# A change to a kernel

A Trainium2 kernel in Tile. Each change is traced through the code before it is run; then its result is given, and at the end why.

## The inputs

From the reference program:

~~~python
D_MODEL = 1024
BATCH = 1
SEQ = 2048
DEPTH = 1
N_META = 16
D_MIX = D_MODEL
GLA_HEADS = 4
GLA_DK = D_MIX // 4 // GLA_HEADS
GLA_DV = D_MIX // 2 // GLA_HEADS
GLA_RANK = 16
GLA_TAU = 16.0
GLA_CHUNK = 64
GLA_PAD = GLA_CHUNK - N_META
SWA_HEADS = 8
SWA_KV_HEADS = 2
SWA_GROUP = SWA_HEADS // SWA_KV_HEADS
SWA_HD = D_MIX // 2 // SWA_HEADS
SWA_WINDOW = 128
SWA_BLOCK = 128
ROPE_DIM = SWA_HD // 4
ROPE_THETA = 500000.0
D_FF = 4 * D_MODEL
EPS = 1e-5
IN_SIZES = (GLA_HEADS * GLA_DK,
            GLA_HEADS * GLA_DK,
            GLA_HEADS * GLA_DV,
            GLA_HEADS * GLA_DV,
            GLA_RANK,
            SWA_HEADS * SWA_HD,
            SWA_KV_HEADS * SWA_HD,
            SWA_KV_HEADS * SWA_HD)
D_IN = sum(IN_SIZES)
kernel_name = "hybrid_gla_swa_sink_meta_layer"
_drawn_inputs = setup_inputs
def setup_inputs(seed: int = 0) -> dict:
    key = jax.random.key(seed)
    ks = jax.random.split(key, 14)
    f32 = jnp.float32
    nrm = lambda k, shape, s: jax.random.normal(k, shape, f32) * s
    return {
        "x": nrm(ks[0], (BATCH, SEQ, D_MODEL), 1.0),
        "meta_tokens": nrm(ks[1], (N_META, D_MODEL), 1.0),
        "norm_mix_w": 1.0 + nrm(ks[2], (DEPTH, D_MODEL), 0.02),
        "w_in": nrm(ks[3], (DEPTH, D_MODEL, D_IN), D_MODEL ** -0.5),
        "w_gate_up": nrm(ks[4], (DEPTH, GLA_RANK, GLA_HEADS * GLA_DK), GLA_RANK ** -0.5),
        "b_gate": nrm(ks[5], (DEPTH, GLA_HEADS * GLA_DK), 0.1),
        "gla_norm_w": 1.0 + nrm(ks[6], (DEPTH, GLA_DV), 0.02),
        "sinks": nrm(ks[7], (DEPTH, SWA_HEADS), 1.0),
        "w_out": nrm(ks[8], (DEPTH, D_MIX, D_MODEL), D_MIX ** -0.5),
        "norm_ff_w": 1.0 + nrm(ks[9], (DEPTH, D_MODEL), 0.02),
        "w_ff1": nrm(ks[10], (DEPTH, D_MODEL, D_FF), D_MODEL ** -0.5),
        "w_ff2": nrm(ks[11], (DEPTH, D_FF, D_MODEL), D_FF ** -0.5),
        "final_norm_w": 1.0 + nrm(ks[12], (D_MODEL,), 0.02),
    }
def setup_inputs(seed=0):
    import zlib
    import numpy as np
    out = dict(_drawn_inputs(seed))
    spreads = {}
    factors = {'norm_mix_w': 3.112,
     'b_gate': 2.82,
     'gla_norm_w': 6.356,
     'sinks': 64.0,
     'norm_ff_w': 10.108,
     'final_norm_w': 8.265}
    for name, (base, spread) in spreads.items():
        noise = np.random.default_rng([zlib.crc32(name.encode()), seed]).standard_normal(out[name].shape)
        drawn = base * np.exp(spread * noise) if base else spread * noise
        out[name] = __import__('jax').numpy.asarray(drawn.astype(out[name].dtype))
    for name, factor in factors.items():
        out[name] = (out[name] * factor).astype(out[name].dtype)
    return out
~~~

## The kernel

This version passes the check below. Parts that the changes do not touch are left out, as marked.

~~~python
# ... lines 1 to 4 stand in the diff
from concourse import mybir
F32 = mybir.dt.float32
F32R = mybir.dt.float32r
U8 = mybir.dt.uint8
U32 = mybir.dt.uint32
AF = mybir.ActivationFunctionType
ALU = mybir.AluOpType
PSUM = bass.MemoryType.PSUM
DRAM = bass.MemoryType.DRAM
P = 128
D = 1024
L = 2048
KT = 8
NM = 16
NB = 512
TB = L // NB
# ... lines 21 to 24 left out
VH = 328
LEVELS = (64, 32, 16, 8, 4, 2, 1)
JOINT = 24
PLAIN = 32 - JOINT
GROUPS = [list(range(0, 8))] + ([list(range(8, PLAIN))] if PLAIN > 8 else [])
HALF_WAY = 3
# ... lines 31 to 36 stand in the diff
    def __init__(self, tc, a, out):
        self.tc, self.nc, self.a, self.out = tc, tc.nc, a, out
    def consts(self, cp):
# ... lines 40 to 42 left out
        self.nmix, self.nff, self.nfin = t[:, 0:8], t[:, 8:16], t[:, 16:24]
        self.sinks, self.hsel, self.gn, self.hmask = t[:, 24:32], t[:, 32:34], t[:, 34:35], t[:, 35:39]
        self.ones = cp.tile([P, P], F32, name="ones", tag="ones")
        nc.vector.memset(self.ones, 1.0)
# ... lines 47 to 50 left out
        ps = self.px.tile([P, NB], F32, name="warm", tag="sx")
        for _ in range(n):
# ... lines 53 to 74 left out
    def sumsq_add(self, src, acc, kt, n=NB, parts=P, fast=False):
        nc = self.nc
        if kt == 0:
            nc.scalar.activation(acc, src, AF.Square)
            return
        s = self.np_.tile([P, NB], F32, name="sq", tag="sq", bufs=3)[:parts, :n]
        nc.scalar.activation(s, src, AF.Square)
        (nc.vector if fast else nc.gpsimd).tensor_tensor(acc, acc, s, ALU.add)
    def rstd_bc(self, acc, n=NB, last=None):
        nc = self.nc
        ps = self.px.tile([P, NB], F32, name="psn", tag="sx")[:, :n]
        nc.tensor.matmul(ps, lhsT=self.ones, rhs=acc, start=True, stop=last is None)
        if last is not None:
            nc.tensor.matmul(ps, lhsT=self.ones, rhs=last, start=False, stop=True)
        return self.rsqrt_of(ps, n)
    def rsqrt_of(self, ps, n=NB):
        rb = self.np_.tile([P, NB], F32, name="rb", tag="rb", bufs=3)[:, :n]
        self.normed = self.rsqrt(self.np_, ps, n, 1.0 / D, rb), self.exped
        return rb
# ... lines 94 to 96 left out
        ps = self.px.tile([P, NB], F32, name="psn", tag="sx")[:n, :m]
        for j, acc in enumerate(accs):
            nc.tensor.matmul(ps[:, j : j + 1], lhsT=acc, rhs=self.ones[:, :1], start=True, stop=True)
        self.rsqrt(self.np_, ps, m, 1.0 / D, out, parts=n)
    def split_w(self, src, n=1024, key=None):
        nc, wp = self.nc, self.wp
        raw = wp.tile([P, 1024], F32, name="raw", tag="raw")[:, :n]
# ... lines 104 to 107 left out
        wh = wp.tile([P, 1024], F32R, name="wh", tag="wh")[:, :n]
        wl = wp.tile([P, 1024], F32R, name="wl", tag="wl")[:, :n]
# ... lines 110 to 112 left out
        if key not in self.low_at:
            nc.vector.tensor_tensor(wl, raw, wh.bitcast(F32), ALU.subtract)
            if key:
                at = self.low_at[key] = len(self.low_at)
                nc.sync.dma_start(out=self.lows[at, :, :n], in_=wl.bitcast(F32))
        return wh, wl
    def unit(self, name, dt=F32R, pool=None):
        pool = pool or self.ap_
        return pool.tile([P, 1024], dt, name=name, tag=pool.name)
# ... lines 122 to 124 left out
    def halves(self, name, dt, keep=None):
        rest = []
        def half():
            if not rest:
                t = self.unit(name, dt)
                if keep is not None:
                    keep.append(t)
                rest.extend((t[:, :NB], t[:, NB:]))
            return rest.pop(0)
        return half
# ... lines 135 to 139 left out
    def mm3(self, ps, wh, wl, ah, al, first, last, skip=False):
        nc = self.nc
        nc.tensor.matmul(ps, lhsT=wh, rhs=ah, start=first, stop=False, skip_group_check=skip)
        nc.tensor.matmul(ps, lhsT=wl, rhs=ah, start=False, stop=False, skip_group_check=skip)
        nc.tensor.matmul(ps, lhsT=wh, rhs=al, start=False, stop=last, skip_group_check=skip)
    def product(self, w, act, nk=KT, k0=0, n=NB, pool=None):
        wh, wl = w
        pool, tag = pool or (self.pd, "d")
        ps = pool.tile([P, NB], F32, name="psd", tag=tag)[:, :n]
# ... lines 149 to 193 left out
    def in_prep(self, blk, between=()):
        nc, a = self.nc, self.a
        acc = self.np_.tile([P, NB], F32, name="acc", tag="acc", bufs=2)
# ... lines 197 to 211 left out
        ps = self.pd.tile([P, NB], F32, name="psd", tag="d")[:, :48]
# ... lines 213 to 224 left out
        st = sp.tile([P, NB], F32, name="st", tag="st", bufs=3)
# ... lines 226 to 246 left out
            pt = self.px.tile([P, NB], F32, name="psn", tag="sx")
# ... lines 248 to 254 left out
        u, accs, rb, ws, xs = [[], []], [], [], [], {}
# ... lines 256 to 264 left out
            t = wp.tile([P, 768], F32, name="raw", tag="w0", bufs=4)
# ... lines 266 to 269 left out
            h = wp.tile([P, 768], F32R, name="wh", tag="h0", bufs=5)[:, :n]
            l = wp.tile([P, 768], F32R, name="wl", tag="l0", bufs=5)[:, :n]
# ... lines 272 to 283 left out
                accs.append(self.np_.tile([P, NB], F32, name="acc", tag="acc", bufs=2))
# ... lines 285 to 289 left out
        raw = {}
# ... lines 291 to 297 left out
        raw[1, 1] = load_w(2, 4)
# ... lines 299 to 303 left out
        raw[1] = raw[1, 1]
# ... lines 305 to 342 left out
    def in_proj(self, hf, sp, pools=None):
        nc, a = self.nc, self.a
        u, rb, accs, cs = [], [], [], []
# ... lines 346 to 390 left out
                    st = sp.tile([P, NB], F32, name="st", tag="st", bufs=3)[:, :VH]
# ... lines 392 to 396 left out
        first, last = range(F_Q, F_Q + 3), range(NFEAT - 3, NFEAT)
# ... lines 398 to 495 left out
        for _ in cover:
            pass
        later = [lambda f=f, v=v: f(v) for f in (rest(7, "12"), fourth, rest(5, "11")) for v in range(2)]
# ... lines 499 to 516 left out
        wh, wl = (self.wp.tile([P, 1024], F32R, name=n, tag=n)[:, : 2 * VH] for n in ("wh", "wl"))
# ... lines 518 to 586 left out
        def store(tok, ch, ps, other=None):
            st = sp.tile([P, NB], F32, name="st", tag="st", bufs=3)[:, :VH]
            if other is None:
                nc.scalar.activation(st, ps, AF.Copy, scale=rt[:, tok : tok + 1])
            else:
                STT(st, ps, rt[:, tok : tok + 1], other, ALU.mult, ALU.add)
            nc.sync.dma_start(out=self.vals[tok, :, ch * VH : (ch + 1) * VH], in_=st)
        order = [(p, i) for p in (1, 2, 6, 7, 4, 5, 3) for i in range(2)]
        at = 2
        def ahead(n):
            nonlocal at
            while at < min(n, len(order)):
                prepare(*order[at])
                at += 1
# ... lines 601 to 604 left out
        one, two, three = {}, {}, {}
# ... lines 606 to 663 left out
        wh = self.wp.tile([P, 1024], F32R, name="wh", tag="wh")
        wl = self.wp.tile([P, 1024], F32R, name="wl", tag="wl")
# ... lines 666 to 680 left out
        lo, up = slice(0, NB), slice(NB, 1024)
# ... lines 682 to 773 left out
        lo, up = slice(0, 64), slice(64, P)
# ... lines 775 to 780 left out
        h1 = kr[up, 2, cols].bitcast(F32)
# ... lines 782 to 792 left out
        blk, j = b // 4, b % 4
# ... lines 794 to 804 left out
        lo, up = slice(0, 64), slice(64, P)
# ... lines 806 to 828 left out
        for _ in range(START):
# ... lines 830 to 885 left out
        st = sp.tile([P, 8, 4], F32, name="sst", tag="sst", bufs=2)
# ... lines 887 to 895 left out
        hs = slice(4 * kv, 4 * kv + 4)
# ... lines 897 to 954 left out
        lo, up = slice(0, 64), slice(64, P)
# ... lines 956 to 986 left out
        ps = self.pd.tile([P, NB], F32, name="lr", tag="d")
# ... lines 988 to 995 left out
        ps = self.gpsum("z")
# ... lines 997 to 1004 left out
        at, n = 0, 512
# ... lines 1006 to 1025 left out
        ps = self.gpsum("kT")
# ... lines 1027 to 1033 left out
        ps = self.gpsum("kv")
# ... lines 1035 to 1049 left out
        wh = gp.tile([P, 256], F32R, name="wgh", tag="kT", bufs=1)
# ... lines 1051 to 1054 left out
        front, last = self.gla_front(gp, self.gla_gates(0, gp)), L // 256 - 1
# ... lines 1056 to 1071 left out
        for _ in gates:
# ... lines 1073 to 1099 left out
        for _ in outs:
# ... lines 1101 to 1115 left out
        for _ in gates:
# ... lines 1117 to 1125 left out
        ps = self.gpsum("lv")
# ... lines 1127 to 1172 left out
        ps = self.pd.tile([P, NB], F32, name="dg", tag="d")
# ... lines 1174 to 1223 left out
    def gla_out(self, b, gp, AT, qB, kT, v, eB):
# ... lines 1225 to 1232 left out
        st = gp.tile([P, 2, 4], F32, name="gst", tag="gst")
# ... lines 1234 to 1247 left out
        ps = self.outer(kT, v, P)
# ... lines 1249 to 1259 left out
        rf = r.rearrange("p a b -> p (a b)")
# ... lines 1261 to 1272 left out
    def load_mix(self, blks, mx, pool=None):
        nc = self.nc
        for i, blk in enumerate(blks):
# ... lines 1276 to 1278 left out
                t = self.wp.tile([P, 1024], F32, name="mx", tag="raw")
# ... lines 1280 to 1288 left out
    def start_mix(self, blks, pool=None):
        mx = []
        return self.load_mix(blks, mx, pool), mx
    def out_proj(self, blk, mx, halloc, acc, after=None, ws=()):
        nc, a = self.nc, self.a
        hs = []
        for m in range(KT):
            w = ws[m] if m < len(ws) else self.split_w(a["wo"][m].rearrange("p k c -> p (k c)"), key=("wo", m))
            h = halloc()
            nc.sync.dma_start(out=h, in_=a["x"][blk, :, m, :])
            ps = yield from self.product(w, lambda k: mx[k])
            nc.vector.tensor_tensor(h, h, ps, ALU.add)
            self.sumsq_add(h, acc, m, fast=True)
            hs.append(h)
            if after:
                after(m, h)
            yield
        return hs
    def acc_tile(self):
        return self.np_.tile([P, NB], F32, name="acc", tag="acc", bufs=2)
    def trunk(self, blk, ahead_of, hid_unit, last):
        nc, a = self.nc, self.a
        ahead, mx = self.ahead or self.start_mix([blk])
        for _ in ahead:
            pass
        self.ahead = None
        acc = self.acc_tile()
        units = []
        def keep(m, h):
            nc.sync.dma_start(out=self.hmid[blk, :, m, :], in_=h)
        hs = yield from self.out_proj(blk, mx[0], self.halves("h", F32, units), acc, keep)
        f = []
        for m in range(KT):
            f.append(self.pair("f"))
# ... lines 1323 to 1336 stand in the diff
                self.rms.append(rb[0])
            r = self.np_.tile([P, NB], F32, name="fr", tag="sq", bufs=3)
            nc.vector.scalar_tensor_tensor(r, ps, 0.0, rb[0], ALU.max, ALU.mult)
            nc.scalar.activation(r, r, AF.Square)
            t = hid_unit(ff)
            h, l = t[:, :NB], t[:, NB:]
            nc.scalar.activation(h, r, AF.Copy)
            nc.vector.tensor_tensor(l, r, h.bitcast(F32), ALU.subtract)
            if last and ff in groups[0]:
                nc.sync.dma_start(out=self.held[ff], in_=t.bitcast(F32))
# ... lines 1347 to 1359 stand in the diff
            for m in range(KT):
                w = self.split_w(lambda t: self.w2_load(t, group, m), len(group) * P, ("w2", g, m))
                ps = yield from self.product(w, lambda k: hid[group[k]], len(group))
                nc.vector.tensor_tensor(hs[m], hs[m], ps, ALU.add)
                if g == len(groups) - 1:
                    if m % 2:
                        nc.sync.dma_start(out=self.hpart[blk, :, m - 1 : m + 1, :], in_=two(units[m // 2]))
                    if not last and m >= 2:
# ... lines 1368 to 1375 stand in the diff
        for g, group in enumerate(groups):
            until = group[-1] + 2 if g < len(groups) - 1 else group[-1] + 1
            while done < until:
                yield from up(done)
# ... lines 1380 to 1402 stand in the diff
        wl = self.wp.tile([P, 1024], F32R, name="wl", tag="wl")
        nc.scalar.activation(wh, src, AF.Copy)
        return (wh, wl), lambda: nc.vector.tensor_tensor(wl, src, wh.bitcast(F32), ALU.subtract)
    def w2_load(self, t, group, m):
        at = 0
        while at < len(group):
            k = group[at] % 8
            n = min(8 - k, len(group) - at)
            src = self.a["w2"][group[at] // 8, m, :, k : k + n, :].rearrange("p k c -> p (k c)")
# ... lines 1412 to 1429 stand in the diff
            self.nc.sync.dma_start(out=u.bitcast(F32), in_=self.held[len(hid)])
            hid.append((u[:, :NB], u[:, NB:]))
    def normed_tile(self, t, u, rb):
        for k in range(2):
            h = t[:, k * NB : (k + 1) * NB]
            m = 2 * u + k
            self.nc.vector.scalar_tensor_tensor(h, h, self.nff[:, m : m + 1], rb, ALU.mult, ALU.mult)
    def stage(self, blks, ax, hb, pq, spots):
        nc = self.nc
        ops = {n: [] for n in range(1, 8)}
        hu = [[], []]
        st = dict(blks=blks, ax=ax, hb=hb, pq=pq, ops=ops, hu=hu, rb=[])
        def op_hi(n, src):
            h, l = self.unit("oh", F32R, spots[n].pop(0)), self.unit("ol", F32R, spots[n].pop(0))
            nc.scalar.activation(h, src, AF.Copy)
            for c in (slice(0, NB), slice(NB, 1024)):
                ops[n].append((h[:, c], l[:, c]))
            return lambda: nc.vector.tensor_tensor(l, src, h.bitcast(F32), ALU.subtract)
        def normed(j, u):
            self.normed_tile(hu[j][u], u, st["rb"][j])
# ... lines 1450 to 1509 stand in the diff
            self.w2_load(raw, GROUPS[0], m)
        else:
            self.nc.sync.dma_start(out=raw, in_=self.a["wo"][m].rearrange("p k c -> p (k c)"))
    def cov_low(self, st, m):
        wl = st.setdefault("cov_wl", {})[m] = self.wp.tile([P, 1024], F32R, name="wl", tag="wl")
        if m > 1:
            at = self.low_at[("w2", 0, m) if st["tail"] else ("wo", m)]
            self.nc.sync.dma_start(out=wl.bitcast(F32), in_=self.lows[at])
        return wl
    def cov_split(self, st, m):
        nc = self.nc
        wh = self.wp.tile([P, 1024], F32R, name="wh", tag="wh")
        wl = st.get("cov_wl", {}).pop(m, None) or self.cov_low(st, m)
        st["cov_wl"].pop(m, None)
        raw = st["cov_raw"].pop(m)
        nc.scalar.activation(wh, raw, AF.Copy)
# ... lines 1526 to 1572 stand in the diff
        nc, a = self.nc, self.a
        tail, blks, ax, hb, pq = (st[n] for n in ("tail", "blks", "ax", "hb", "pq"))
        hu, rb, ops, op_hi, normed = (st[n] for n in ("hu", "rb", "ops", "op_hi", "normed"))
# ... lines 1576 to 1581 stand in the diff
        def raw_tile(name):
            return self.wp.tile([P, 1024], F32, name=name, tag="raw")
        def w_load(j, i):
# ... lines 1585 to 1588 left out
        def hi_a(j):
            w, W[j]["lo_a"] = w_hi(W[j]["r0"])
# ... lines 1591 to 1612 left out
        lows = {}
        def hi(n, u, src):
            lows[n, u] = op_hi(n, src)
        b11, b21, b12, b22 = hu[0][:2], hu[0][2:], hu[1][:2], hu[1][2:]
        t1 = [None, None]
# ... lines 1618 to 1620 left out
        def sum_2(u):
            TT(b11[u], b22[u], t1[u], ALU.subtract)
            hi(6, u, b11[u])
        def sum_3(u):
            TT(b12[u], b22[u], b12[u], ALU.subtract)
        def sum_4(u):
            TT(b21[u], b21[u], b11[u], ALU.subtract)
        add_up = lambda: (sums(0), sum_d(0))
        now = 0
        chain = [
            (1.23, 0, lambda: sum_1(0)),
            (1.23, 0, lambda: sum_2(0)),
            (1.23, 0, lambda: sum_1(1)),
# ... lines 1634 to 1647 stand in the diff
            (0, 0, lambda: hi_b(0)),
            (1.23, 6, lambda: W[0]["lo_b"]()),
            (0, 0, lambda: hi(7, 0, b12[0]), 16),
            (0, 0, lambda: hi(7, 1, b12[1])),
            (0, 0, lambda: hi_c(0)),
            (1.23, 7, lambda: lows[7, 0]()),
            (1.23, 5, lambda: W[0]["lo_c"]()),
            (1.23, 7, lambda: lows[7, 1]()),
            (0, 0, lambda: hi_d(0), 17),
            (0, 0, lambda: hi(4, 0, b21[0])),
            (0.69, 8, lambda: W[0]["lo_d"]()),
            (0, 0, lambda: hi(4, 1, b21[1]), 18),
            (1.23, 4, lambda: lows[4, 0]()),
            (1.23, 4, lambda: lows[4, 1]()),
            (0, 0, lambda: hi(3, 0, b22[0]), 19),
            (0, 0, lambda: hi(3, 1, b22[1])),
# ... lines 1664 to 1677 stand in the diff
            budget += us
            while chain and budget >= chain[0][0] and (len(chain[0]) < 4 or now >= chain[0][3]):
                cost, _, fn = chain.pop(0)[:3]
                budget -= cost
                fn()
# ... lines 1683 to 1698 stand in the diff
            if i % 2 == 0:
                if i // 2 + 1 < 8:
                    self.cov_split(st, i // 2 + 1)
                if i // 2 + 2 < 8 and i // 2 + 2 not in st["cov_raw"]:
# ... lines 1703 to 1752 stand in the diff
                c = slice(k * P, (k + 1) * P)
                self.mm3(ps, wh[:, c], wl[:, c], h, l, first and k == 0, k == 3, True)
# ... lines 1755 to 1757 left out
        def bank(i):
            pool, tag = ((self.pd, "d"), (pq, "q"))[i]
# ... lines 1760 to 1775 left out
        def close_2(o):
            TT(o["u2"], o["c11"], o["t5"], ALU.add)
            o["t4"], _ = self.pair("t4", F32)
            TT(o["t4"], o["s"], o["u2"], ALU.subtract)
        if tail:
            W2 = Second(self, ax, hb, pq, ((0, 1, 2, 3), (4, 5, 6)), 0, 0, hops, (self.hres[0], self.hres[1]))
            W2.add_last()
# ... lines 1783 to 1790 stand in the diff
            mids = old is not None and old["j"] < full
            for slot, (n, b) in enumerate(((1, "b0"), (6, "b1"), (2, "b0"), (5, "b2"), (7, "b1"), (4, "b3"), (3, "b2"))):
                if n in (5, 4):
                    o[b] = bank(n == 4)
                todo = plan[min(j, 1)][slot] if nxt else ""
# ... lines 1796 to 1798 left out
                if mids and slot == 2:
                    to_ops(old, ((0, "c00"), (1, "s"), (2, "c11")))
                if mids and slot == 3:
# ... lines 1802 to 1855 left out
                if slot == 5:
# ... lines 1857 to 1859 left out
                if "c" in todo:
                    hi_c(j + 1)
# ... lines 1862 to 1869 stand in the diff
        close_0(old)
        W2.prepare_lo(1)
        while later:
            later.pop(0)()
        if not tail:
            to_ops(old, ((1, "s"), (2, "c11")))
            W2.job(0, lambda: (close_1(old), to_ops(old, ((4, "t5"), (6, "t3")))), front=True)
# ... lines 1877 to 1886 stand in the diff
    def last_down(self, blks, hs, units, hid, ws, rest, pq):
        nc = self.nc
        pools = ((self.pd, "d"), (pq, "q"))
        def final(nb, c, acc, sq=None):
            n = c.stop - c.start
            rf = self.rstd_bc(acc[:, c], n, sq)
            yield
            for m in (0, 1, 4, 5):
                h = units[nb][m % 2][m // 4].rearrange("p (two c) -> p two c", two=2)[:, :, c]
                o = self.unit("o", F32).rearrange("p (k c) -> p k c", k=1024 // n)[:, :2, :]
                nc.vector.tensor_tensor(o, h, rf.unsqueeze(1).to_broadcast([P, 2, n]), ALU.mult)
# ... lines 1898 to 1900 left out
        for nb, c in [(0, slice(0, NB)), (1, slice(0, 256)), (1, slice(256, NB))]:
            n = c.stop - c.start
            tail = nb == 1 and c.stop == NB
# ... lines 1904 to 1939 left out
        for _ in todo:
            pass
    def drive(self, dense, until=lambda: False):
        for _ in dense:
            self.mix_stage()
            if until():
                return
    def mix_stage(self):
        for s in list(self.streams):
            if next(s, self) is self:
# ... lines 1950 to 1953 left out
    def run(self):
        tc, nc = self.tc, self.nc
        nc.scalar.preload_act_table_set("natural_log_exp_and_others")
# ... lines 1957 to 1963 stand in the diff
        self.half_way = False
        with (
            tc.tile_pool(name="scratch", bufs=1, space=DRAM) as dr,
            tc.tile_pool(name="const", bufs=1) as cp,
            tc.tile_pool(name="norm", bufs=1) as self.np_,
            tc.tile_pool(name="wts", bufs=3) as self.wp,
            tc.tile_pool(name="acts", bufs=16) as self.ap_,
            contextlib.ExitStack() as rest,
            tc.tile_pool(name="pd", bufs=3, space=PSUM) as self.pd,
            tc.tile_pool(name="px", bufs=2, space=PSUM) as self.px,
        ):
            self.feat = dr.tile([TB, P, NFEAT, NB], F32, name="feat", tag="feat")
            self.vals = dr.tile([L // P, P, VC], F32, name="vals", tag="vals")
            self.mix = dr.tile([TB, P, KT, NB], F32, name="mix", tag="mix")
            self.hres = dr.tile([2, P, KT, NB], F32, name="hres", tag="hres")
            self.hops = dr.tile([7, 7, P, 2, NB], F32, name="hops", tag="hops")
            self.hops_j = dr.tile([JOINT // 4, 7, P, 2, NB], F32, name="hops_j", tag="hops_j")
            self.hmid = dr.tile([2, P, KT, NB], F32, name="hmid", tag="hmid")
            self.hpart = dr.tile([2, P, KT, NB], F32, name="hpart", tag="hpart")
# ... lines 1983 to 1989 stand in the diff
            sa = left.enter_context(tc.tile_pool(name="sa", bufs=1, side="right"))
            metas = contextlib.ExitStack()
            self.mp = metas.enter_context(tc.tile_pool(name="mp", bufs=1, side="right"))
            with (
                tc.tile_pool(name="w0", bufs=1) as w0,
                tc.tile_pool(name="pe", bufs=3, space=PSUM) as pe,
# ... lines 1996 to 1998 left out
            with (
                tc.tile_pool(name="tw", bufs=16) as self.tw,
                tc.tile_pool(name="vw", bufs=1) as self.vw,
                tc.tile_pool(name="pe", bufs=3, space=PSUM) as self.pe,
# ... lines 2003 to 2006 left out
            with (
                tc.tile_pool(name="pm", bufs=1, space=PSUM) as self.pm,
                tc.tile_pool(name="mixc", bufs=1) as mc,
                tc.tile_pool(name="swa", bufs=1) as sp,
                tc.tile_pool(name="gla", bufs=1) as gp,
            ):
# ... lines 2013 to 2023 left out
                hb = self.hb = rest.enter_context(tc.tile_pool(name="hb", bufs=5, side="right"))
                hid_unit = lambda ff: self.unit("hid", F32R, hb if ff % 9 < 5 else self.ap_)
                self.drive(self.trunk(0, lambda: self.start_mix([1]), hid_unit, False))
                last = self.trunk(1, None, lambda ff: self.unit("hid", F32R), True)
                self.drive(last, lambda: self.half_way)
                self.need_mix(16)
            with (
                tc.tile_pool(name="ax", bufs=16) as ax,
                tc.tile_pool(name="pq", bufs=3, space=PSUM) as pq,
            ):
# ... lines 2034 to 2040 stand in the diff
        (0, 0, False, "c21", ALU.add),
        (3, 3, False, "c21", ALU.add),
# ... lines 2043 to 2048 left out
    def __init__(self, lay, ax, hb, pq, groups, flip, k0, hops, srcs):
        self.lay, self.nc, self.a, self.ax, self.hb, self.pq = lay, lay.nc, lay.a, ax, hb, pq
        self.w_hi, self.k0, self.hops, self.srcs = lay.w_hi, k0 // 2, hops, srcs
# ... lines 2052 to 2054 left out
        for pairs in groups:
# ... lines 2056 to 2067 left out
        self.R, self.B, self.w, self.b, self.acc, self.low = {}, {}, {}, {}, {}, {}
# ... lines 2069 to 2083 left out
        for s in range(2, len(self.steps)):
            self.job(s - self.AHEAD, self.prepare, s)
        for u in range(2):
            self.job(3 * n, self.sum_acc, "f", "e", "f", u)
            self.job(3 * n + 1, self.sum_acc, "e", "e", "x", u)
        self.hid, self.ws, self.raw = [None] * 4, [None] * 8, {}
    def add_last(self):
        for k, at in enumerate((34, 36, 39, 40)):
            self.job(at - 4, self.load_hid, k)
            self.job(at, self.split_hid, k)
# ... lines 2094 to 2117 stand in the diff
    def load_r(self, kp, quad):
        t = self.R[kp, quad] = self.lay.unit("rw", F32, self.ax)
        k = 2 * (self.k0 + kp)
        src = self.a["w2q"][k : k + 2, :, quad * NB : (quad + 1) * NB]
        self.nc.sync.dma_start(out=two(t), in_=src.rearrange("k p c -> p k c"))
    def load_b(self, s):
        st = self.steps[s]
        t = self.B[s] = self.lay.unit("b", F32)
        self.nc.sync.dma_start(out=two(t), in_=self.hops[st["kp"], st["op"]])
    def load_acc(self, name, j, odd, pool=None):
        self.acc[name] = []
# ... lines 2129 to 2146 left out
        self.hid[k] = self.split(self.raw["h", k])
# ... lines 2148 to 2158 left out
    def sum_4(self, kp):
        self.combine(kp, 1, 1, 0, ALU.subtract)
# ... lines 2161 to 2163 left out
        st = self.steps[s]
# ... lines 2165 to 2176 left out
    def before(self, slot):
        if slot % 2 == 0:
            self.do(slot // 2)
        if slot == -4:
            self.prepare_hi(0)
        elif slot == -2:
            self.prepare_lo(0)
            self.prepare_hi(1)
    def do(self, at):
        for fn in self.jobs.pop(at, ()):
            fn()
    def run(self):
        lay, nc = self.lay, self.nc
        pools = ((lay.pd, "d"), (self.pq, "q"))
# ... lines 2191 to 2196 left out
        for s, st in enumerate(self.steps):
# ... lines 2198 to 2212 left out
        acc = self.acc
        tiles = {n: [acc[n][m // 2][:, (m % 2) * NB : (m % 2 + 1) * NB] for m in range(4)] for n in ("c11", "c21", "e", "f")}
        hs = [[None] * KT for _ in range(2)]
# ... lines 2216 to 2218 left out
        rest = [lambda: evict(*read)]
# ... lines 2220 to 2274 left out
    hs = np.zeros((P, 2), np.float32)
# ... lines 2276 to 2293 left out
~~~

## The check

Each version is built for the chip and then run in the instruction-level simulator with its race detector on. The run must end, and the outputs must be finite and agree with the reference within bounds. A version can fail by a data race, a semaphore race, a deadlock, NaN or inf, wrong values, a read of memory that it has not written, or a refusal by the build. The simulator fills memory that was never written with NaN and refuses most reads of bytes that still belong to an earlier tile. Tile gives a tile its slot at its first write; tiles of one tag take their slots in the order in which the code first writes them, while other ready work may be reordered; a deadlock over slots is found when the kernel is built.

## Change 1, to the kernel above

~~~diff
--- before.py
+++ after.py
@@ -1,4 +1,5 @@
 import contextlib
+import itertools
 import numpy as np
 import concourse.bass as bass
 import concourse.tile as tile
@@ -31,6 +32,8 @@
 F_SK, F_SQ, F_Q, F_K, F_R = 0, 1, 5, 7, 9
 NFEAT = 13
 START, PACE = 9, 9
+HU = ((12, 9), (10, 7), (7, 4), (5, 2))
+HELD = ((3, (1, 1, 0)), (2, (1, 0, 0)), (1, (1, 0)))
 def two(t):
     return t.rearrange("p (k c) -> p k c", k=2)
 class Layer:
@@ -1323,14 +1326,14 @@
             self.split_scaled(hs[m], self.nff[:, m : m + 1], f[m])
         rb = []
         hid = {}
-        early = self.early_steps = self.early()
+        early = self.early() if last else None
         ws = []
         def weights(ff):
             return self.split_w(a["w1"][ff].rearrange("p k c -> p (k c)"), key=("w1", ff))
         def up(ff):
             w = ws.pop() if ws else weights(ff)
             ps = yield from self.product(w, lambda k: f[k])
-            if last and HALF_WAY - 2 < ff < PLAIN - 1:
+            if last and 0 < ff < PLAIN - 1:
                 ws.append(weights(ff + 1))
             if not rb:
                 rb.append(self.rstd_bc(acc))
@@ -1347,13 +1350,8 @@
             else:
                 hid[ff] = h, l
             if last:
-                self.half_way = ff >= HALF_WAY
-                if ff <= HALF_WAY:
+                for _ in range(8 // PLAIN):
                     next(early, None)
-                    next(early, None)
-                else:
-                    for _ in range(3):
-                        next(self.prefetch, None)
             yield
         def down(g):
             group = groups[g]
@@ -1368,8 +1366,6 @@
                         self.ahead = self.ahead or ahead_of()
                         for _ in range(2 if len(group) < 8 else 3):
                             next(self.ahead[0], None)
-                if last:
-                    next(self.prefetch, None)
                 yield
         groups = GROUPS
         done = 0
@@ -1380,23 +1376,10 @@
                 done += 1
             if g or not last:
                 yield from down(g)
-    def outputs(self, blk, tiles):
-        nc = self.nc
-        acc = self.acc_tile()
-        for m in range(KT):
-            self.sumsq_add(tiles[m], acc, m, fast=True)
-            if m % 2:
-                yield
-        rf = self.rstd_bc(acc)
-        yield
-        for m in range(KT + 1):
-            if m < KT:
-                h = tiles[m]
-                nc.vector.scalar_tensor_tensor(h, h, self.nfin[:, m : m + 1], rf, ALU.mult, ALU.mult)
-            if m:
-                nc.sync.dma_start(out=self.out[blk, :, m - 1, :], in_=tiles[m - 1])
-            if m % 2 == 0:
-                yield
+        if last:
+            for _ in early:
+                pass
+            yield from self.third()
     def w_hi(self, src):
         nc = self.nc
         wh = self.wp.tile([P, 1024], F32R, name="wh", tag="wh")
@@ -1412,18 +1395,33 @@
             self.nc.sync.dma_start(out=t[:, at * P : (at + n) * P], in_=src)
             at += n
     def early(self):
-        nc = self.nc
-        self.hu0, (self.mix2, self.mx2) = [], self.start_mix([2], lambda k: self.hb if k < 5 else self.ap_)
-        for u in range(4):
-            t = self.unit("hu", F32)
-            nc.sync.dma_start(out=two(t), in_=self.hmid[0, :, 2 * u : 2 * u + 2, :])
-            self.hu0.append(t)
-        yield
-        for u in range(6):
-            next(self.mix2)
-            if u < 4:
-                self.normed_tile(self.hu0[u], u, self.rms[0])
-            yield
+        mix, self.mx2 = self.start_mix([2], lambda k: self.hb if k < 5 else self.ap_)
+        yield from mix
+    def third(self):
+        nc = self.nc
+        self.hu = [[], []]
+        def before():
+            for blk in range(2):
+                for u in range(4):
+                    t = self.unit("hu", F32)
+                    nc.sync.dma_start(out=two(t), in_=self.hmid[blk, :, 2 * u : 2 * u + 2, :])
+                    self.hu[blk].append(t)
+                yield
+            for blk in range(2):
+                for u in range(4):
+                    self.normed_tile(self.hu[blk][u], u, self.rms[blk])
+                    if u % 2:
+                        yield
+        self.prefetch = before()
+        units = []
+        def after(m, h):
+            if m % 2:
+                nc.sync.dma_start(out=self.hres[0, :, m - 1 : m + 1, :], in_=two(units[m // 2]))
+            self.half_way = m >= HALF_WAY
+            for _ in range(2):
+                next(self.prefetch, None)
+        self.acc2 = self.acc_tile()
+        yield from self.out_proj(2, self.mx2[0], self.halves("h", F32, units), self.acc2, after)
     def held_units(self, hid, pools):
         for pool in pools:
             u = self.unit("hid", F32R, pool)
@@ -1450,60 +1448,34 @@
         st.update(op_hi=op_hi, normed=normed)
         return st
     def joint_pair(self, blks, ax, hb, pq):
-        nc, a = self.nc, self.a
-        spots = {1: [ax] * 4, 2: [ax] * 4, 6: [ax] * 4, 5: [None] * 4, 7: [hb] * 4, 4: [hb, ax, None, None], 3: [ax] + [None] * 3}
+        spots = {
+            1: [hb] * 4, 2: [ax] * 4, 6: [ax] * 4, 5: [None] * 4, 7: [ax] * 4,
+            4: [hb, ax, None, None], 3: [ax] + [None] * 3,
+        }
         st = self.stage(blks, ax, hb, pq, spots)
         st.update(tail=False, rb=self.rms, t1=[None, None])
-        for _ in self.early_steps:
-            pass
-        st["mx"], mix = self.mx2, self.mix2
-        hu = st["hu"]
-        hu[0] += self.hu0
-        self.hu0 = None
-        def load():
-            for u in range(4):
-                t = self.unit("hu", F32, ax)
-                nc.gpsimd.dma_start(out=two(t), in_=self.hmid[blks[1], :, 2 * u : 2 * u + 2, :])
-                hu[1].append(t)
-        def norm(u):
-            st["normed"](1, u)
-            st["normed"](1, u + 1)
-        def op(n, u):
-            st["op_hi"](n, hu[0][u])()
-            st["op_hi"](n, hu[0][u + 1])()
-        def prefetch():
-            load()
-            for _ in range(3):
-                next(mix, None)
-                yield
-            op(1, 0)
-            next(mix, None)
-            yield
-            norm(0)
-            yield
-            norm(2)
-            yield
-            op(2, 2)
-            yield
-            for _ in mix:
-                yield
-        self.prefetch = prefetch()
+        for j in range(2):
+            st["hu"][j] += self.hu[j]
+        self.hu = None
+        mix, st["mx"] = self.start_mix([3], ax)
+        self.prefetch = itertools.chain(self.prefetch, mix)
         return st
     def joint_run(self, st):
-        nc = self.nc
         for _ in self.prefetch:
             pass
         for m in range(3):
             self.cov_load(st, m)
         self.cov_split(st, 0)
-        st["hid"], st["units"], st["acc"] = st["mx"][0], [], self.acc_tile()
-        for u in range(4):
-            t = self.unit("h", F32)
-            nc.sync.dma_start(out=two(t), in_=self.a["x"][2, :, 2 * u : 2 * u + 2, :])
-            st["units"].append(t)
-        st["hs"] = [st["units"][m // 2][:, (m % 2) * NB : (m % 2 + 1) * NB] for m in range(KT)]
+        st["hid"], st["units"], st["acc"], st["hs"] = st["mx"][0], [], self.acc_tile(), []
+        for u in range(2):
+            self.cov_unit(st, u)
         with self.tc.manual_schedule():
             self.ordered(st)
+    def cov_unit(self, st, u):
+        t = self.unit("h", F32)
+        self.nc.sync.dma_start(out=two(t), in_=self.a["x"][3, :, 2 * u : 2 * u + 2, :])
+        st["units"].append(t)
+        st["hs"] += [t[:, :NB], t[:, NB:]]
     def cov_load(self, st, m):
         raw = st.setdefault("cov_raw", {})[m] = self.wp.tile([P, 1024], F32, name="raw", tag="raw")
         if st["tail"]:
@@ -1526,47 +1498,16 @@
         if m < 2:
             nc.vector.tensor_tensor(wl, raw, wh.bitcast(F32), ALU.subtract)
         st.setdefault("cov_w", {})[m] = wh, wl
-    def tail_pair(self, blks, ax, hb, pq):
-        nc, a = self.nc, self.a
-        spots = {1: [ax] * 4, 2: [ax] * 4, 6: [ax] * 4, 5: [ax] * 3 + [None], 7: [hb] * 4, 4: [hb] + [None] * 3, 3: [None] * 4}
+    def tail_stage(self, blks, ax, hb, pq):
+        spots = {
+            1: [hb] * 4, 2: [ax] * 4, 6: [None] * 4, 5: [ax, ax, None, None], 7: [ax] * 4,
+            4: [ax, ax, None, None], 3: [hb, ax, ax, ax],
+        }
         st = self.stage(blks, ax, hb, pq, spots)
-        st.update(tail=True, t1=[ax, ax], hs=self.left[0], rb=[self.rb2], hid=[])
-        ahead, mx = self.ahead
-        self.ahead = None
-        acc = st["acc"] = self.acc_tile()
-        hu, normed, op_hi = st["hu"], st["normed"], st["op_hi"]
-        for u in range(4):
-            t = self.unit("hu", F32)
-            nc.sync.dma_start(out=two(t), in_=self.hres[0, :, 2 * u : 2 * u + 2, :])
-            hu[0].append(t)
-        done = []
-        def store(m, h):
-            nc.sync.dma_start(out=self.hres[1, :, m, :], in_=h)
-        def after(m, h):
-            done.append((m, h))
-            if m:
-                store(*done[m - 1])
-            for _ in range((2, 2, 0, 2, 1, 1, 1, 1)[m]):
-                next(self.finish, None)
-            if m in (4, 5):
-                normed(0, 2 * m - 8)
-                normed(0, 2 * m - 7)
-            if m in (6, 7):
-                op_hi(m - 5, hu[0][2 * m - 12])()
-                op_hi(m - 5, hu[0][2 * m - 11])()
-            if m == 3:
-                self.held_units(st["hid"], [hb] * 5)
-            if m == 7:
-                self.cov_load(st, 0)
-                self.cov_load(st, 1)
-                self.held_units(st["hid"], [None] * 3)
-                store(m, h)
-        for _ in ahead:
-            pass
-        yield from self.out_proj(blks[1], mx[0], self.halves("h", F32, hu[1]), acc, after, self.left[1])
-        for _ in self.finish:
-            pass
-        self.cov_split(st, 0)
+        st.update(tail=True, t1=[None, None], hid=[])
+        return st
+    def tail_pair(self, st):
+        st["hs"] = self.left[0]
         with self.tc.manual_schedule():
             self.ordered(st)
     def ordered(self, st):
@@ -1576,6 +1517,8 @@
         hs1, hid3, w_hi = st["hs"], st["hid"], self.w_hi
         nj, j0, full = (16, 0, 14) if tail else (JOINT // 2, PLAIN // 2, JOINT // 2)
         hops = self.hops if tail else self.hops_j
+        nk = len(GROUPS[0]) if tail else KT
+        rest = self.rest if tail else []
         lo_half, up_half = slice(0, NB), slice(NB, 1024)
         TT = nc.vector.tensor_tensor
         W = {}
@@ -1634,14 +1577,14 @@
             (1.23, 0, lambda: sum_2(1)),
             (1.23, 6, lambda: lows[6, 0]()),
             (1.23, 6, lambda: lows[6, 1]()),
+            (1.23, 0, lambda: sum_4(0)),
+            (1.23, 0, lambda: sum_4(1)),
             (0, 0, lambda: hi(5, 0, t1[0])),
             (1.23, 0, lambda: sum_3(0)),
             (1.23, 5, lambda: lows[5, 0]()),
             (0, 0, lambda: hi(5, 1, t1[1])),
             (1.23, 0, lambda: sum_3(1)),
             (1.23, 5, lambda: lows[5, 1]()),
-            (1.23, 0, lambda: sum_4(0)),
-            (1.23, 0, lambda: sum_4(1)),
             (0, 0, lambda: hi_a(0), 10),
             (1.23, 1, lambda: W[0]["lo_a"]()),
             (2.8, 0, add_up, 12),
@@ -1664,14 +1607,16 @@
             (1.23, 3, lambda: lows[3, 0]()),
             (1.23, 3, lambda: lows[3, 1]()),
         ]
-        if tail:
-            chain[:0] = [
-                (3.0, 0, lambda: rb.append(self.rsqrt_of(psn))),
-                (1.38, 0, lambda: normed(1, 0)),
-                (1.38, 0, lambda: normed(1, 1)),
-                (1.38, 0, lambda: normed(1, 2)),
-                (1.38, 0, lambda: normed(1, 3)),
-            ]
+        chain[:0] = [
+            (0, 0, lambda: hi(1, 0, b11[0])),
+            (0, 0, lambda: hi(1, 1, b11[1])),
+            (1.23, 1, lambda: lows[1, 0]()),
+            (0, 0, lambda: hi(2, 0, b21[0])),
+            (1.23, 1, lambda: lows[1, 1]()),
+            (0, 0, lambda: hi(2, 1, b21[1])),
+            (1.23, 2, lambda: lows[2, 0]()),
+            (1.23, 2, lambda: lows[2, 1]()),
+        ]
         budget = 0.0
         def work(us):
             nonlocal budget
@@ -1683,16 +1628,16 @@
         def need(n):
             while any(c[1] == n for c in chain):
                 work(max(chain[0][0] - budget, 0))
-        psn, adds = None, None
+        adds = None
         def cov_add(m, ps):
             TT(hs1[m], hs1[m], ps, ALU.add)
             if tail:
-                nc.sync.dma_start(out=self.hone[m // 2, :, m % 2, :], in_=hs1[m])
+                nc.sync.dma_start(out=self.hone[1, m // 2, :, m % 2, :], in_=hs1[m])
                 return
             if 0 < m < KT - 1:
                 self.sumsq_add(hs1[m - 1], st["acc"], m - 1, fast=True)
             if m % 2:
-                nc.sync.dma_start(out=self.hres[0, :, m - 1 : m + 1, :], in_=two(st["units"][m // 2]))
+                nc.sync.dma_start(out=self.hres[1, :, m - 1 : m + 1, :], in_=two(st["units"][m // 2]))
         for i in range(16):
             m, half = i // 2, i % 2
             now = i
@@ -1703,50 +1648,54 @@
                     self.cov_load(st, i // 2 + 2)
             if i in (6, 11):
                 w_load(0, int(i == 11))
+            if not tail and i in (3, 7):
+                self.cov_unit(st, (i + 1) // 4 + 1)
             if half == 0:
                 ps = self.pd.tile([P, NB], F32, name="psd", tag="d")
             wh, wl = st["cov_w"][m]
-            for k in range(4 * half, 4 * half + 4):
+            for k in range(nk // 2 * half, nk // 2 * (half + 1)):
                 c = slice(k * P, (k + 1) * P)
-                self.mm3(ps, wh[:, c], wl[:, c], *hid3[k], k == 0, k == 7)
-            if i == 1 and tail:
-                psn = self.px.tile([P, NB], F32, name="psn", tag="sx")
-                nc.tensor.matmul(psn, lhsT=self.ones, rhs=st["acc"], start=True, stop=True)
+                self.mm3(ps, wh[:, c], wl[:, c], *hid3[k], k == 0, k == nk - 1)
             if adds:
                 cov_add(*adds)
             adds = (m, ps) if half else None
             if i >= (2 if tail else 0):
                 work(2.72 - ((0.69 if tail else 1.38) if half == 0 else 0))
+            if tail and i < 2:
+                for _ in range(6):
+                    if rest:
+                        rest.pop(0)()
         cov_add(*adds)
         now = 16
         if not tail:
             budget = 0.0
-        f_acc, f_state = None, {}
-        def f_load(u):
-            t = f_state[u] = self.unit("h1", F32)
-            nc.sync.dma_start(out=two(t), in_=self.hone[u])
-        def f_square(u, i):
-            nonlocal f_acc
-            if f_acc is None:
-                f_acc = self.acc_tile()
-            self.sumsq_add(f_state[u][:, i * NB : (i + 1) * NB], f_acc, 2 * u + i, fast=True)
-        def f_norm():
-            f_state["rf"] = self.rstd_bc(f_acc)
-        def f_scale(u, i):
-            h = f_state[u][:, i * NB : (i + 1) * NB]
+        f_acc, f_state = [None, None], {}
+        def f_load(b, u):
+            t = f_state[b, u] = self.unit("h1", F32)
+            nc.sync.dma_start(out=two(t), in_=self.hone[b, u])
+        def f_square(b, u, i):
+            if f_acc[b] is None:
+                f_acc[b] = self.acc_tile()
+            self.sumsq_add(f_state[b, u][:, i * NB : (i + 1) * NB], f_acc[b], 2 * u + i, fast=True)
+        def f_norm(b):
+            f_state["rf", b] = self.rstd_bc(f_acc[b])
+        def f_scale(b, u, i):
+            h = f_state[b, u][:, i * NB : (i + 1) * NB]
             m = 2 * u + i
-            nc.vector.scalar_tensor_tensor(h, h, self.nfin[:, m : m + 1], f_state["rf"], ALU.mult, ALU.mult)
+            nc.vector.scalar_tensor_tensor(h, h, self.nfin[:, m : m + 1], f_state["rf", b], ALU.mult, ALU.mult)
             if i:
-                nc.sync.dma_start(out=self.out[1, :, m - 1 : m + 1, :], in_=two(f_state[u]))
+                nc.sync.dma_start(out=self.out[b, :, m - 1 : m + 1, :], in_=two(f_state[b, u]))
         later = []
         if not tail:
-            later.append(lambda: setattr(self, "rb2", self.rstd_bc(st["acc"])))
-        for of in (f_square, f_scale) if tail else ():
-            for u in range(4):
-                later += [lambda u=u: f_load(u), lambda: None, lambda: None]
-                later += [lambda u=u, i=i, of=of: of(u, i) for i in range(2)]
-            if of is f_square:
-                later += [lambda: None, f_norm]
+            later.append(lambda: st2["rb"].append(self.rstd_bc(self.acc2)))
+            later.append(lambda: st2["rb"].append(self.rstd_bc(st["acc"])))
+        for b in range(2) if tail else ():
+            for of in (f_square, f_scale):
+                for u in range(4):
+                    later += [lambda b=b, u=u: f_load(b, u), lambda: None, lambda: None]
+                    later += [lambda b=b, u=u, i=i, of=of: of(b, u, i) for i in range(2)]
+                if of is f_square:
+                    later += [lambda: None, lambda b=b: f_norm(b)]
         def pair_product(ps, w, n, first):
             wh, wl = w
             for k, (h, l) in enumerate(ops[n]):
@@ -1783,8 +1732,10 @@
         else:
             pairs = tuple(range(nj // 2))
             part = self.hpart[0], self.hmid[1]
-            W2 = Second(self, ax, hb, pq, (pairs[:3], pairs[3:]), 1, PLAIN // 2, hops, (part[0], part[1]))
-            W2.add_mix(st)
+            n = 3 + len(pairs) % 2
+            W2 = Second(self, ax, hb, pq, (pairs[:n], pairs[n:]), 1, PLAIN // 2, hops, (part[0], part[1]))
+            st2 = self.tail_st = self.tail_stage([2, 3], ax, hb, pq)
+            W2.add_tail(st2)
         for j in range(nj):
             o = {"j": j, "b0": bank(0), "b1": bank(1)}
             nxt = j < nj - 1
@@ -1862,8 +1813,10 @@
                     sum_d(j + 1)
                 if slot == 6:
                     relu2(o["s"])
-                if j >= 2 and slot in (3, 6, 0) and later:
-                    later.pop(0)()
+                if j >= 2 and slot in (3, 6, 0):
+                    for _ in range(2):
+                        if later:
+                            later.pop(0)()
                 if j >= nj - 2:
                     W2.before(7 * (j - nj) + slot)
             old = o
@@ -1877,10 +1830,11 @@
             W2.job(1, lambda: (close_2(old), to_ops(old, ((5, "u2"), (3, "t4")))), front=True)
         hs, units, hid, ws, rest = W2.run()
         if not tail:
-            for fn in rest:
-                fn()
-            self.finish = self.outputs(blks[0], hs[0])
-            self.left = hs[1], W2.wo
+            self.rest = rest
+            rest.pop(0)()
+            for m in range(KT):
+                rest.append(lambda m=m: nc.sync.dma_start(out=self.hone[0, m // 2, :, m % 2, :], in_=hs[0][m]))
+            self.left = (hs[1],)
             return
         for _ in self.last_down(blks, hs, units, hid, ws, rest, pq):
             pass
@@ -1957,7 +1911,6 @@
         self.have_v = self.have_s = self.have_r = 0
         self.done_s = self.done_g = 0
         self.ahead = None
-        self.finish = None
         self.left = None
         self.rms = []
         self.low_at = {}
@@ -1983,7 +1936,7 @@
             self.lows = dr.tile([4 + KT + PLAIN + KT * len(GROUPS), P, 1024], F32, name="lows", tag="lows")
             self.held = dr.tile([8, P, 1024], F32, name="held", tag="held")
             self.hlast = dr.tile([4, P, 2, NB], F32, name="hlast", tag="hlast")
-            self.hone = dr.tile([4, P, 2, NB], F32, name="hone", tag="hone")
+            self.hone = dr.tile([2, 4, P, 2, NB], F32, name="hone", tag="hone")
             self.consts(cp)
             self.warm_up()
             left = contextlib.ExitStack()
@@ -2034,7 +1987,7 @@
                 st = self.joint_pair([0, 1], ax, hb, pq)
                 self.drive(last)
                 self.joint_run(st)
-                self.drive(self.tail_pair([2, 3], ax, hb, pq))
+                self.tail_pair(self.tail_st)
 class Second:
     AHEAD = 2
     ORDER = (
@@ -2094,24 +2047,23 @@
         for mp, at in enumerate((42, 44, 45, 47)):
             self.job(at - 5, self.load_w, mp)
             self.job(at, self.split_ws, mp)
-    def add_mix(self, st):
+    def add_tail(self, st):
         lay, end = self.lay, len(self.steps)
-        lay.ahead = lay.start_mix([3], self.ax)
-        self.wo = []
-        def ahead():
-            next(lay.ahead[0], None)
-        for i in range(4):
-            self.job(end - 10 + 2 * i, ahead)
-            self.job(end - 8 + 2 * i, ahead)
-        def wo_load():
-            self.raw["wo"] = lay.wp.tile([P, 1024], F32, name="raw", tag="raw")
-            self.nc.sync.dma_start(out=self.raw["wo"], in_=self.a["wo"][0].rearrange("p k c -> p (k c)"))
-        def wo_split():
-            w, lo = lay.w_hi(self.raw["wo"])
-            lo()
-            self.wo.append(w)
-        self.job(end - 6, wo_load)
-        self.job(end - 1, wo_split)
+        def load(j, u):
+            t = lay.unit("hu", F32, self.ax)
+            self.nc.sync.dma_start(out=two(t), in_=lay.hres[j, :, 2 * u : 2 * u + 2, :])
+            st["hu"][j].append(t)
+        def norm(j, u):
+            st["normed"](j, u)
+        for i, (at, then) in enumerate(HU):
+            for u in range(2):
+                self.job(end - at, load, i // 2, 2 * (i % 2) + u)
+                self.job(end - then + u, norm, i // 2, 2 * (i % 2) + u)
+        for at, pools in HELD:
+            self.job(end - at, lay.held_units, st["hid"], [self.ax if p else None for p in pools])
+        self.job(end - 3, lay.cov_load, st, 0)
+        self.job(end - 2, lay.cov_load, st, 1)
+        self.job(end - 1, lay.cov_split, st, 0)
     def job(self, at, fn, *args, front=False):
         jobs = self.jobs.setdefault(at, [])
         jobs.insert(0 if front else len(jobs), lambda: fn(*args))
~~~

### Trace

1. Hunks in order.
- `itertools`, `HU`, `HELD` are added.
- `up`: weights are prefetched from ff 1; `early` advances `8 // PLAIN` per ff. PLAIN is 8, so once per ff.
- `trunk`: `third()` follows; `outputs` goes.
- `early`/`third`: block 2's out projection moves into the dense part; `hu` units in `acts`, `hmid`, `hres[0]`, `acc2`.
- `joint_pair`/`joint_run`: new `spots`, mix of block 3 in `ax`, `cov_unit` on `x[3]`.
- `tail_stage`/`tail_pair`: new spots; the dense out projection goes.
- `ordered`: chain order, `hone[2, ...]`, `rest`, two `rb`, two pops per slot.
- `add_tail` replaces `add_mix`: `hu`, held and cov loads as jobs in W2.

2. Names and call order. Does `joint_pair` read `self.hu` before it is filled? `half_way` becomes true at m = 3. `after` advances `before()` twice per m: m = 0 runs both load groups, m = 1 and m = 2 the four norm pairs. At m = 3 both lists hold four normed units, so `st["hu"][j] += self.hu[j]` sees them. `rms[1]` was appended in the first `up`. `hmid[1]` was stored by `keep` in the same trunk, and DRAM tiles are tracked.

3. `acts` slots (16) in the last trunk. The h units end at the split, because `down` is not run. f takes 8, mx2 takes 3 (k = 5..7), hid rotates through the rest and each is freed by its `held` store. In `third`: mx2 3 + h 4 + hu 8 = 15. That fits. `hb` takes mx2's five, after trunk 0's hids end.

4. Joint prefetch. After `joint_pair`, `self.prefetch` is the chain with mix [3]. m = 4..7 advance it twice each and `joint_run` drains it. `need_mix(16)` comes earlier in program order, so block 3's mix is written. For mix [2], `early` issues no later mix step sooner than the old code did; the guard inside `load_mix` is among the left-out lines.

5. Joint `ax` (16): mix 8, op 2 four, op 6 four make 16. Op 7 needs four more. Its `hi(7, ...)` entry is gated at now >= 16, when the mix operands have had their last matmul in the cov loop. Ops 4 and 3 take one each afterwards. `hb`: op 1 four and op 4 one make 5.

6. Joint `acts`: does it overflow? hu 8 and h 2 at the start, t1 2 gives 12; the third h at i = 3 gives 13. `sum_4` now precedes `hi(5, 0, ...)`, so b11's two units are done first (op 6's lows precede it). Even with all four h alive: 6 + 4 + 2 + op 5's 4 = 16. The first h is freed after `cov_add` of m = 1 and 2, so the true peak is lower. This is the point of the moved lines.

7. Are the chain moves sound in value? `lows[1, u]` reads b11 before `sum_2` overwrites it; `lows[2, u]` reads b21 before `sum_4`. `sum_3` touches b12 and b22 only, `sum_4` b21 and b11 only, so their swap changes nothing.

8. Does `hi_a` still come in time for the three `raw` slots? Before it stand 16 entries of 1.23, 19.68. Joint budget is 4.06 per two trips: 20.30 after i = 9. Tail, from i = 2, 4.75 per two trips: 19.0 after i = 9, 21.03 at i = 10. Both meet the gate at 10, so the weight loads at 6 and 11 are consumed as planned.

9. `cov_unit` at i = 3 and 7 gives u = 2 and 3. `hs1` is the same list that `+=` extends, so `hs1[4]` exists when m = 4 is added at i = 10. Output goes to `hres[1]` from `x[3]`; `third` fills `hres[0]` from block 2. Both match `self.hres[0], self.hres[1]` in the tail's Second and blks [2, 3].

10. `acc` has two slots: `acc2` and `st["acc"]` are both alive at once, the earlier two having been read. Both are read by the first two `later` entries, popped together at j = 2, slot 0, where the old single entry was. The closure names `st2`, bound before that loop. The `rb` tag has three slots; `rms` ends with the norms in `before`, leaving room for the two appended.

11. `add_tail`. Six pairs give `n = 3`. `steps` is printed only in part, so `end` is symbolic. Loads at end-12, -10, -7, -5; norms at -9/-8, -7/-6, -4/-3, -2/-1: each norm follows its load and the list order is u = 0..3. `held_units` appends 3 + 3 + 2 = 8 in `held` order. `cov_load` at -3 and -2 precedes `cov_split` at -1. `ax`: 8 hu + 4 held + a last quartet of rw = 16 at most; other W2 tiles lie in left-out lines.

12. Tail `ax`: hu 8 + held 4 + op 2's four = 16. Op 5's first pair wants two more. `sum_4` has by then ended b11's two units, so they fit. Op 7 waits for now >= 16, after held is free. `hb`: op 1 four, op 3 one.

13. Tail `acts`: hs0 4 + hs1 4 + held 4 = 12. Op 6 would add 4 and t1 2. The work starts only at i = 2, and i = 0, 1 pop up to 12 of `rest`, the last eight being hs0's stores. With hs0 gone: 4 + 4 + 2 + 4 = 14, then op 5's second pair 16. This holds if `rest` keeps at most four entries beyond the stores; its building is left out. The first one, `evict(*read)`, which reads the matmul result, still runs at once.

14. Output. `hone[0]` comes from `rest`, `hone[1]` from `cov_add`; `f_load` reads both from j = 2. `later` has 2 x 42 = 84 entries, and 14 trips x 3 slots x 2 pops = 84. `f_acc[b]` and `("rf", b)` are kept per block, and out[0], out[1] are written by pairs of m. Nothing else stored them after `outputs` went.

15. Weighing. No race or bad value was found: Tile's tracked tiles order the new DRAM paths. The riskiest place is slot pressure in manual order, tail op 5 on `ax`; the moved `sum_4` lines close it. What remains open is `rest`'s length and W2's hidden tiles; the latter would show as a slot deadlock at build. The forecast is a pass.

Verdict before the run: it passes the check (chance of passing: 72 in 100).

### Result

The version passed the check.

## Why change 1 passed

A near version deadlocked:

~~~text
DeadlockException: Deadlock detected!
Tile oh_13450 (needed by I-13452, InstActivation from kernel.py::1442) is waiting for a slot of tag 'ax' of pool 'ax' (bufs=16); all of that tag's slots are held by hid_13193, hid_13195, hid_13227, hid_13229, hid_13261, hu_12838, hu_12840, hu_12912, hu_12914, hu_13035, hu_13037, hu_13117, hu_13119, oh_13347, oh_13363, ol_13348.
Tile raw_13498 (needed by I-13499, InstDMACopy from kernel.py::1395) is waiting for a slot of tag 'raw' (without tag= or offset=, a tile's tag is its name) of pool 'wts' (bufs=3); all of that tag's slots are held by r_13415, raw_13413, raw_13458.
[cut]
~~~

From that version to this one:

~~~diff
--- before.py
+++ after.py
@@ -34,5 +34,5 @@
 START, PACE = 9, 9
 HU = ((12, 9), (10, 7), (7, 4), (5, 2))
-HELD = ((3, (1, 1, 0)), (2, (1, 1, 0)), (1, (1, 0)))[:]
+HELD = ((3, (1, 1, 0)), (2, (1, 0, 0)), (1, (1, 0)))
 def two(t):
     return t.rearrange("p (k c) -> p k c", k=2)
@@ -1501,6 +1501,6 @@
     def tail_stage(self, blks, ax, hb, pq):
         spots = {
-            1: [hb] * 4, 2: [ax] * 3 + [None], 6: [None] * 4, 5: [ax, ax, None, None], 7: [ax] * 4,
-            4: [ax] * 4, 3: [hb, ax, ax, None],
+            1: [hb] * 4, 2: [ax] * 4, 6: [None] * 4, 5: [ax, ax, None, None], 7: [ax] * 4,
+            4: [ax, ax, None, None], 3: [hb, ax, ax, ax],
         }
         st = self.stage(blks, ax, hb, pq, spots)
@@ -1578,4 +1578,6 @@
             (1.23, 6, lambda: lows[6, 0]()),
             (1.23, 6, lambda: lows[6, 1]()),
+            (1.23, 0, lambda: sum_4(0)),
+            (1.23, 0, lambda: sum_4(1)),
             (0, 0, lambda: hi(5, 0, t1[0])),
             (1.23, 0, lambda: sum_3(0)),
@@ -1584,6 +1586,4 @@
             (1.23, 0, lambda: sum_3(1)),
             (1.23, 5, lambda: lows[5, 1]()),
-            (1.23, 0, lambda: sum_4(0)),
-            (1.23, 0, lambda: sum_4(1)),
             (0, 0, lambda: hi_a(0), 10),
             (1.23, 1, lambda: W[0]["lo_a"]()),
~~~

The tightest place is the tail's `ax` tag, 16 slots under `manual_schedule()`. When op 5 is reached, eight `hu` units, four held units (`HELD` gives 2 + 1 + 1) and op 2's four tiles fill it. Op 5's first pair, `5: [ax, ax, None, None]`, wants two more.

`sum_4` is the last reader of `b11`: `TT(b21[u], b21[u], b11[u], ALU.subtract)`. With both `sum_4` entries before `hi(5, 0, t1[0])`, `b11`'s two units are free by then, and 14 + 2 = 16.

The near version had five held units and three op 2 tiles in `ax`, again 16 with the eight `hu`. The message lists exactly those: five `hid`, eight `hu`, `oh`, `oh`, `ol`. The waiting `oh_13450` is op 5's first tile: op 1 is in `hb` and op 6 in `acts`, so it is the next `oh` that the chain puts in `ax` after op 2's. There `sum_4` came after op 5, so the release stood behind the wait. The `raw` wait likely follows from it, since `hi_a`, which consumes a weight load, and the next `cov_split` activations, which consume the other `raw` tiles, are written after the waiting activation.

The changed counts alone would not help: 4 + 8 + 4 is also 16, so with the old order op 5 would still find no slot (not run). The rule, that tiles of a tag take slots in written order at first write and a closed cycle fails the build, comes from the stated check and the message.

On a chip. No chip run of this version is shown, and a pass in the simulator leaves that open.

The trace in hindsight. The forecast was right. Step 12 decided it: 8 + 4 + 4 = 16, with `sum_4` freeing two units for op 5; step 15 named those lines. One sentence is not borne out: step 6 calls the joint part's `acts` the point of the moved lines, but the near version kept the old order there, and its message shows the tail's `ax`, which is reached only after the joint part. The other steps hold.

Step 12 stopped short of ops 4 and 3 on `ax`. Recounted, with the low tile first written in `lows`, the tag reaches 16 and not 17, because `lows[3, 0]` ends one `b22` unit before `lows[3, 1]` writes.

Step 4 rested on `load_mix`'s guard, step 11 on W2's other `ax` tiles and step 13 on the length of `rest`, all left out. The pass settles these doubts for the build.

To carry over. When a change fills a tag's slots exactly under a manual schedule, list the holders at each new first write, and check that the last reader of some holder does not stand behind the waiting write, on its engine or through work that depends on it.
